# A change to a kernel

A Trainium2 kernel in raw Bass. Each change is traced through the code before it is run; then its result is given, and at the end why.

## The inputs

From the reference program:

~~~python
D_MODEL = 1024
BATCH = 1
SEQ = 512
DEPTH = 1
DEC_BATCH = 1
DEC_SEQ = 32
PAST_LEN = 256
CHUNK = 64
Q_BLOCK = 128
HEAD_DIM = 64
N_HEADS_A = 8
N_HEADS_B = 8
WIDTH_A = N_HEADS_A * HEAD_DIM
WIDTH_B = N_HEADS_B * HEAD_DIM
IDX_HEADS = 8
IDX_DIM = 64
TOPK_MAX = 256
ROPE_THETA = 500000.0
EPS = 1e-6
NEG_INF = -1e30
D_IN = 4 * WIDTH_A + IDX_HEADS * IDX_DIM + IDX_DIM + IDX_HEADS + 4 * WIDTH_B + 2 * D_MODEL
kernel_name = "dsa_stickbreaking_gated_hybrid_step"
_drawn_inputs = setup_inputs
def setup_inputs(seed: int = 0) -> dict:
    key = jax.random.key(seed)
    ks = jax.random.split(key, 16)
    nrm = lambda k, shape, scale: jax.random.normal(k, shape, jnp.float32) * scale
    return {
        "x_prompt": nrm(ks[0], (BATCH, SEQ, D_MODEL), 1.0),
        "x_sample": nrm(ks[1], (DEC_BATCH, DEC_SEQ, D_MODEL), 1.0),
        "cache_a_k": nrm(ks[2], (DEPTH, DEC_BATCH, PAST_LEN, N_HEADS_A, HEAD_DIM), 1.0),
        "cache_a_v": nrm(ks[3], (DEPTH, DEC_BATCH, PAST_LEN, N_HEADS_A, HEAD_DIM), 1.0),
        "cache_idx_k": nrm(ks[4], (DEPTH, DEC_BATCH, PAST_LEN, IDX_DIM), 1.0),
        "cache_b_k": nrm(ks[5], (DEPTH, DEC_BATCH, PAST_LEN, N_HEADS_B, HEAD_DIM), 1.0),
        "cache_b_v": nrm(ks[6], (DEPTH, DEC_BATCH, PAST_LEN, N_HEADS_B, HEAD_DIM), 1.0),
        "norm_g": 1.0 + nrm(ks[7], (DEPTH, D_MODEL), 0.02),
        "w_in": nrm(ks[8], (DEPTH, D_MODEL, D_IN), D_MODEL ** -0.5),
        "q_norm_g": 1.0 + nrm(ks[9], (DEPTH, HEAD_DIM), 0.02),
        "k_norm_g": 1.0 + nrm(ks[10], (DEPTH, HEAD_DIM), 0.02),
        "idx_k_norm_g": 1.0 + nrm(ks[11], (DEPTH, IDX_DIM), 0.02),
        "w_a_out": nrm(ks[12], (DEPTH, WIDTH_A, D_MODEL), WIDTH_A ** -0.5),
        "w_b_out": nrm(ks[13], (DEPTH, WIDTH_B, D_MODEL), WIDTH_B ** -0.5),
        "w_o": nrm(ks[14], (DEPTH, D_MODEL, D_MODEL), D_MODEL ** -0.5),
    }
def setup_inputs(seed=0):
    import zlib
    import numpy as np
    out = dict(_drawn_inputs(seed))
    spreads = {}
    factors = {'cache_b_k': 3.033, 'norm_g': 2.844, 'q_norm_g': 8.0, 'idx_k_norm_g': 2.759}
    for name, (base, spread) in spreads.items():
        noise = np.random.default_rng([zlib.crc32(name.encode()), seed]).standard_normal(out[name].shape)
        drawn = base * np.exp(spread * noise) if base else spread * noise
        out[name] = __import__('jax').numpy.asarray(drawn.astype(out[name].dtype))
    for name, factor in factors.items():
        out[name] = (out[name] * factor).astype(out[name].dtype)
    return out
~~~

## The kernel

This version passes the check below. Parts that the changes do not touch are left out, as marked.

~~~python
from contextlib import ExitStack
import numpy as np
import concourse.bass as bass
from concourse import mybir
F32 = mybir.dt.float32
F32R = mybir.dt.float32r
BF16 = mybir.dt.bfloat16
ALU = mybir.AluOpType
ACT = mybir.ActivationFunctionType
AX = mybir.AxisListType
P = 128
D = 1024
KC = D // P
SEQ, DEC, PAST = 512, 32, 256
NT = SEQ + DEC
HALF_NT = NT // 2
H, HD = 8, 64
PAIRS = H // 2
W = H * HD
# ... lines 20 to 24 left out
KEYS = SEQ + SKEYS
EPS = 1e-6
NEG = -1e30
TAKEN = -3e38
ROT = HD // 4
HR = ROT // 2
UC = 256
TILES = [(0, P), (P, P), (2 * P, P), (3 * P, P), (SEQ, DEC)]
QA, KA, VA, UA, QI = (W * i for i in range(5))
KI = QI + W
# ... lines 35 to 39 left out
KW = HD + H
FIRST = KW + W
FIRST_AT = NT + 1
# ... lines 43 to 45 left out
KIND = {"vb": "tm", "ka": "tm", "qa": "tm", "va": "tm", "kb": "fm", "qb": "fm", "ub": "fm", "ua": "fm"}
COL = {"vb": VB, "kb": KB, "qb": QB, "ka": KA, "qa": QA, "va": VA, "ua": UA, "ub": UB}
UNITS = [(n, KIND[n[:2]]) for n in ("vb0", "vb1", "ka0", "ka1", "kb0", "kb1", "qb0", "qb1", "ub0", "qa0", "qa1", "ub1",
                                    "ua0", "ua1", "va0", "va1")]
N_PROJ = len(UNITS)
EARLY_GATES = 2
# ... lines 52 to 54 left out
FAST = [f"gate{d}" for d in range(3, D // P)]
# ... lines 56 to 58 left out
U = {name: i for i, (name, _) in enumerate(UNITS)}
GROUPS = []
# ... lines 61 to 105 left out
    elif _g in PRE_B:
        BANK.append((6, 7, 2, 3)[PRE_B.index(_g) % 4])
    elif _g in B_FILL:
        BANK.append((7, 2, 3)[B_FILL.index(_g) % 3])
    elif _g in POST_B:
        BANK.append((7, 6)[POST_B.index(_g) % 2])
    elif _g in A_FILL:
# ... lines 113 to 118 left out
    return sum(1 for k in range(g + 1) if ON_ACT[k] == act)
# ... lines 120 to 124 left out
def unit_cols(u):
    return 2 * EC * P if UNITS[u][1] == "mix" else KC * UC
# ... lines 127 to 133 stand in the diff
    return sum(UNITS[v][1] == "tm" for v in range(U[name] + 1))
def big_index(u):
    return sum(kind != "mix" for _, kind in UNITS[:u])
ITEMS = ([("iq", p) for p in range(PAIRS)] + [("ik", 0), ("is", 0)]
# ... lines 138 to 144 left out
SUM_FIRST = 6
DOTS = [(h, b) for b in SCORED[:3] for h in range(H)] + [(0, "s"), (4, "s")]
# ... lines 147 to 153 stand in the diff
QUARTER = KC * UC // 4
SLOT = 7 * QUARTER
PRODUCTS = [("p1", "b11", "x11", "a"), ("p5", "t1", "s1", "b"), ("p6", "t2", "s2", "a"), ("p3", "b22", "s4", "b"),
# ... lines 157 to 162 stand in the diff
def build(nc, x_kw_qi, cache_a_k, cache_a_v, cache_idx_k, cache_b_k, cache_b_v, q_norm_g, k_norm_g,
          idx_k_norm_g, rope_const, w_units, w_mixes,
          y_fm, new_a_k_p, new_a_v_p, new_idx_k_p, new_b_k_fm, new_b_v_p,
          new_a_k_s, new_a_v_s, new_idx_k_s, new_b_v_s):
    with ExitStack() as ctx:
        place = [(nc.sbuf_base + 63) // 64 * 64]
        def sb_at(name, cols, dt, at):
            return nc.alloc_sbuf_tensor_at(name, [P, cols], dt, offset=at)
        def sb(name, cols, dt=F32):
            at = place[0]
            place[0] += (4 * cols + 31) // 32 * 32
            return sb_at(name, cols, dt, at)
        def sem(name):
            return ctx.enter_context(nc.semaphore(name))
# ... lines 177 to 182 stand in the diff
        whi = by(2, sb("whi", 2 * KC * UC, F32R)[:, :])
        wlo = by(2, sb("wlo", 2 * KC * UC, F32R)[:, :])
        at_v = place[0]
        vals = by(7, sb("vals", 7 * W)[:, :])
        at_q = place[0]
# ... lines 188 to 191 left out
        at_tm = place[0]
# ... lines 193 to 197 left out
        at_wk = place[0]
# ... lines 199 to 254 left out
        v_flat = sb_at("gates_v", 7 * W, F32, at_v)[:, :]
        gates = ([by(2, wk_flat[:, c:c + 2 * NT]) for c in (4096, 4096 + 2 * NT, 0, 2 * NT, 4 * NT)]
                 + [by(2, v_flat[:, c:c + 2 * NT]) for c in (0, 2 * NT, 4 * NT)])
        ohi_a = by(PAIRS, sb_at("ohi_a", PAIRS * NT, F32R, at_tm)[:, :])
# ... lines 259 to 265 stand in the diff
            s_hi[n] = by(KC // 2, sb_at(f"{n}_hi", half_x, F32R, at_tm + 8 * k * half_x)[:, :])
            s_lo[n] = by(KC // 2, sb_at(f"{n}_lo", half_x, F32R, at_tm + 8 * k * half_x + 4 * half_x)[:, :])
        s_sum = {n: by(KC // 2, v) for n, v in (("s1", wk_flat[:, 4096:4096 + half_x]),
                                                ("s2", wk_flat[:, 4096 + half_x:4096 + 2 * half_x]),
                                                ("s4", q_flat[:, PAIRS * NT:PAIRS * NT + half_x]),
                                                ("s3", q_flat[:, PAIRS * NT + half_x:PAIRS * NT + 2 * half_x]))}
        assert at_tm + 24 * half_x <= at_wk
        for n, c, h in (("x11", 0, 0), ("x12", 4, 0), ("s3", 0, 1), ("x22", 4, 1)):
# ... lines 274 to 279 stand in the diff
        assert at_q + 8 * SLOT <= at_tm and at_whi + 8 * SLOT <= at_v
        PS = ctx.enter_context(nc.psum_tensor("PS", [P, 8 * 512], F32))
        ps = by(8, PS[:, :])
        flat = PS[:, :]
        x_in = [sem(f"x_in{c}") for c in range(KC)]
        f_in, x0_in, x_hi0 = sem("f_in"), sem("x0_in"), sem("x_hi0")
        raw_ready = [sem("raw_ready0"), sem("raw_ready1")]
        const_in, cache_i_in, cache_bk_in, cache_bv_in, cache_ak_in, cache_av_in, res_in = (
            sem(n) for n in ("const_in", "cache_i_in", "cache_bk_in", "cache_bv_in", "cache_ak_in", "cache_av_in",
                             "res_in"))
        w_hi, w_lo, const_ready = (sem(n) for n in ("w_hi", "w_lo", "const_ready"))
        x_sq, x_added, x_ss, x_mean, x_rs = (sem(n) for n in ("x_sq", "x_added", "x_ss", "x_mean", "x_rs"))
        x_hi, x_lo, f_hi, f_lo, x_st = (sem(n) for n in ("x_hi", "x_lo", "f_hi", "f_lo", "x_st"))
        f_hi0, chunk_done, xs_scaled, xn_hi, xn_lo = (
            sem(n) for n in ("f_hi0", "chunk_done", "xs_scaled", "xn_hi", "xn_lo"))
        kw_done, kw_raw_out, qi_done, qi_out, qi_rows = (
            sem(n) for n in ("kw_done", "kw_raw_out", "qi_done", "qi_out", "qi_rows"))
        r_wide_ready, rb_done, rb_out = (sem(n) for n in ("r_wide_ready", "rb_done", "rb_out"))
        sample_rows, group_done, group_act, group_dve = (
            sem(n) for n in ("sample_rows", "group_done", "group_act", "group_dve"))
        kw_tr, kw_out, ki_ss, ki_rs, i_rows = (sem(n) for n in ("kw_tr", "kw_out", "ki_ss", "ki_rs", "i_rows"))
        item_done, item_hi, item_lo, item_out = (sem(n) for n in ("item_done", "item_hi", "item_lo", "item_out"))
        dot_done, relu_done, acc_done = (sem(n) for n in ("dot_done", "relu_done", "acc_done"))
        topk_step, bias_done, bias_rep = (sem(n) for n in ("topk_step", "bias_done", "bias_rep"))
        k_rows, q_rows = sem("k_rows"), sem("q_rows")
        squared, summed_up, rooted, neg_done = (sem(n) for n in ("squared", "summed_up", "rooted", "neg_done"))
        z_begun, z_done, sig_done, scan_done, a_done, at_done, at_out, pv_done, pv_out = (
            sem(n) for n in ("z_begun", "z_done", "sig_done", "scan_done", "a_done", "at_done", "at_out", "pv_done", "pv_out"))
        lg_done, mx_done, e_done, p_done, pt_done, pt_out, av_done, av_out = (
            sem(n) for n in ("lg_done", "mx_done", "e_done", "p_done", "pt_done", "pt_out", "av_done", "av_out"))
        u_sig, o_hi, o_lo, q_turned = (sem(n) for n in ("u_sig", "o_hi", "o_lo", "q_turned"))
        gates_done, gates_sig, mix_done, mix_used, mixed, m_hi, m_lo = (
            sem(n) for n in ("gates_done", "gates_sig", "mix_done", "mix_used", "mixed", "m_hi", "m_lo"))
        s_summed, s_high, s_low, s3_moved, s3_high, s3_low = (
# ... lines 314 to 324 stand in the diff
        def rows_s(ap):
            return ap.rearrange("a b s h d -> (a b s) (h d)") if len(ap.shape) == 5 else ap.rearrange("a b s d -> (a b s) d")
        def halved(h):
            return slice(HALF_NT * h, HALF_NT * (h + 1))
# ... lines 329 to 338 left out
        def gates_counted(d, f):
            return 2 * (d - EARLY_GATES) + f + 1
        block = ctx.enter_context(nc.Block())
        @block.sync
# ... lines 343 to 354 stand in the diff
                if c >= 2:
                    sp.wait_ge(x_in[max(c - 3, 0)], 16)
                sp.dma_start(stage(c), x_kw_qi[c]).then_inc(x_in[c], 16)
            load_unit("vb0")
            sp.dma_start(rope, rope_const).then_inc(const_in, 16)
            sp.dma_start(gk[:, 0, :], q_norm_g).then_inc(const_in, 16)
            sp.dma_start(gk[:, 1, :], k_norm_g).then_inc(const_in, 16)
            sp.dma_start(gk[:, 2, :], idx_k_norm_g).then_inc(const_in, 16)
            load_unit("vb1")
            sp.dma_start(past_i, cache_idx_k).then_inc(cache_i_in, 16)
# ... lines 365 to 367 left out
            sp.dma_start(vals[:, 4:6, :], rows_p(cache_b_v)).then_inc(cache_bv_in, 16)
# ... lines 369 to 394 left out
            sp.dma_start(kT[:, :, SEQ:SEQ + PAST], cache_a_k).then_inc(cache_ak_in, 16)
            load_unit("gate0")
            sp.wait_ge(pv_done, N_STEPS)
            sp.dma_start(vals[:, 4:6, :], rows_p(cache_a_v)).then_inc(cache_av_in, 16)
            load_unit("gate1")
            sp.wait_ge(sample_rows, sample_units("va1"))
            group_out_wait(sp, LAST_GROUP[U["va1"]])
            sp.dma_start(rows_p(new_a_v_p), vals[:, 0:4, :]).then_inc(st_va, 16)
            sp.dma_start(rows_s(new_a_v_s), vals[0:DEC, 6, :]).then_inc(st_va, 16)
# ... lines 404 to 418 stand in the diff
                sp.wait_ge(s, 32)
        @block.tensor
        def _(pe):
            PASSES = ((0, 0), (0, 1), (1, 0))
            xpart, wpart, fpart = (xhi, xlo), (whi, wlo), (fhi, flo)
# ... lines 424 to 444 left out
            for b in range(2):
                mm = pe.matmul(ps[0:2 * DEC, 4, :], xst[:, 0, :], fpart[b][:, 0, KW:FIRST], start=(b == 0), stop=False)
            mm.then_inc(chunk_done, 1)
            for c in range(1, KC):
                pe.wait_ge(x_lo, c + 1)
                pe.wait_ge(f_lo, c + 1)
                for h in range(2):
                    for k, (a, b) in enumerate(PASSES):
                        mm = pe.matmul(ps[0:KW, 6 + h, 0:HALF_NT], fpart[b][:, c, 0:KW], xpart[a][:, c, halved(h)],
# ... lines 454 to 469 left out
                for t, (t0, n) in enumerate(TILES[0:4]):
                    for k, (a, b) in enumerate(PASSES):
                        mm = pe.matmul(ps[:, t, :], xpart[a][:, c, t0:t0 + n], fpart[b][:, c, KW:FIRST],
# ... lines 473 to 480 left out
                for b in range(2):
                    mm = pe.matmul(ps[0:2 * DEC, 4, :], xst[:, c, :], fpart[b][:, c, KW:FIRST],
# ... lines 483 to 744 left out
            def fast_gate(i):
                banks = FAST_BANKS[i % 2]
                for n, form, block_, b in PRODUCTS:
                    part = [form in p for p in PARTS].index(True)
# ... lines 749 to 776 left out
                    opens = n in ("p1", "p5", "p2")
                    for c in range(KC // 2):
                        for k, (a, w) in enumerate(PASSES):
                            mm = pe.matmul(ps[:, banks[b], 0:HALF_NT], weights_of(i, form, w)[:, c, :],
# ... lines 781 to 785 left out
            mpart = (mhi, mlo)
            def o_of(part, br, c):
                return olo[:, PAIRS * br + c, :] if part else (ohi_b if br else ohi_a)[:, c, :]
            def mix(d):
                uu = U[f"mix{d}"]
                pe.wait_ge(w_lo, direct_index(uu) + 1)
                if d == 0:
                    pe.wait_ge(f_dve, 3 * len(FAST))
                elif d == 1:
                    pe.wait_ge(f_act, 4 * len(FAST))
                else:
                    pe.wait_ge(mix_used, d - 1)
                for br in (1, 0):
                    for h in range(2):
                        k = 0
                        for c in range(EC):
                            if d == 0 and h == 0:
                                pe.wait_ge(o_lo, PAIRS * (1 - br) + c + 1)
                            for a, b in PASSES:
                                mm = pe.matmul(ps[:, MIX_BANK[d] + 2 * br + h, 0:HALF_NT],
# ... lines 806 to 837 stand in the diff
            def link(ins):
                chain[0] += 1
                ins.then_inc(act_chain, 1)
                act.wait_ge(act_chain, chain[0])
            def w_high(name):
                uu = U[name]
                act.wait_ge(raw_ready[uu % 2], raw_count(uu))
                if uu >= 2:
                    v = uu - 2
                    kind, d = UNITS[v][1], UNITS[v][0][3:]
                    if v < GROUPED:
                        act.wait_ge(group_done, LAST_GROUP[v] + 1)
# ... lines 850 to 860 stand in the diff
            for c in range(KC):
                if c == 0:
                    act.wait_ge(x0_in, 16)
                    act.activation(xhi[:, 0, halved(0)], x_of(0)[:, halved(0)], ACT.Copy, scale=gain_of(0)).then_inc(x_hi0, 1)
# ... lines 865 to 868 left out
                if c == 0:
                    act.activation(xhi[:, 0, halved(1)], x_of(0)[:, halved(1)], ACT.Copy, scale=gain_of(0)).then_inc(x_hi, 1)
# ... lines 871 to 913 left out
            def evacuate(g):
                uu, part = GROUPS[g]
# ... lines 916 to 1129 left out
            def fast_high(i, part):
# ... lines 1131 to 1141 left out
                first = PARTS[part][0]
                o, n = QUARTER * FORMS[first], QUARTER * len(PARTS[part])
                if first in QUAD:
                    src = raw[:, uu % 2, QUARTER * QUAD[first]:QUARTER * QUAD[first] + n]
                else:
                    act.wait_ge(t_done, 3 * i + (1 if first == "t1" else 3))
                    src = slots_t[i % 2][:, o:o + n]
# ... lines 1149 to 1169 left out
            for i in range(len(FAST)):
# ... lines 1171 to 1182 left out
                taken(i, "p4", 0, 1)
                if i < EARLY_GATES:
                    group_out_wait(act, LAST_GROUP[U[f"gate{i}"]])
                    act.activation(gates[i], gates[i], ACT.Sigmoid).then_inc(gates_sig, 2)
                act.wait_ge(f_dve, 3 * i + 3)
# ... lines 1188 to 1199 stand in the diff
            def link(ins):
                chain[0] += 1
                ins.then_inc(dve_chain, 1)
                dve.wait_ge(dve_chain, chain[0])
            def w_low(name):
# ... lines 1205 to 1211 stand in the diff
                    dve.wait_ge(f_in, 16)
                    dve.tensor_copy(fhi[:, 0, :], first_of(0)).then_inc(f_hi0, 1)
                    dve.wait_ge(x_hi0, 1)
                dve.wait_ge(x_hi, c + 1)
                dve.scalar_tensor_tensor(xlo[:, c, :], x_of(c), gain_of(c), xhi[:, c, :].bitcast(F32),
                                         ALU.mult, ALU.subtract).then_inc(x_lo, 1)
# ... lines 1218 to 1221 left out
                dve.tensor_tensor(flo[:, c, :], first_of(c), fhi[:, c, :].bitcast(F32), ALU.subtract).then_inc(f_lo, 1)
# ... lines 1223 to 1561 left out
                dve.tensor_copy(s3_sum, s_sum["s3"]).then_inc(s3_moved, 1)
# ... lines 1563 to 1573 left out
                dve.tensor_tensor(t["t2"], q[QUAD["b22"]], t["t1"], ALU.subtract).then_inc(t_done, 1)
                dve.wait_ge(t_done, 2)
                dve.tensor_tensor(t["t4"], q[QUAD["b21"]], t["t2"], ALU.subtract).then_inc(t_done, 1)
# ... lines 1577 to 1602 left out
            def fast_low(i, part):
# ... lines 1604 to 1606 left out
                uu, first = U[FAST[i]], PARTS[part][0]
                o, n = QUARTER * FORMS[first], QUARTER * len(PARTS[part])
                lo, hi = slots_lo[i % 2][:, o:o + n], slots_hi[i % 2][:, o:o + n].bitcast(F32)
                if first in QUAD:
                    src = raw[:, uu % 2, QUARTER * QUAD[first]:QUARTER * QUAD[first] + n]
                else:
                    src = slots_t[i % 2][:, o:o + n]
# ... lines 1614 to 1620 left out
            dve.tensor_tensor(s_lo["s3"], s3_sum, s_hi["s3"].bitcast(F32), ALU.subtract).then_inc(s3_low, 1)
# ... lines 1622 to 1632 left out
            def weight_sums(i):
# ... lines 1634 to 1642 left out
                both = slots_t[i % 2][:, QUARTER * FORMS["t1"]:QUARTER * (FORMS["t1"] + 2)]
# ... lines 1644 to 1646 left out
                dve.tensor_tensor(t["t2"], q[QUAD["b22"]], t["t1"], ALU.subtract).then_inc(t_done, 1)
                dve.wait_ge(t_done, 3 * i + 2)
                dve.tensor_tensor(t["t4"], q[QUAD["b21"]], t["t2"], ALU.subtract).then_inc(t_done, 1)
            for i in range(len(FAST)):
# ... lines 1651 to 1654 left out
                added(i, "p3", 3, 1, 0)
                next_low(i, 2)
                added(i, "p7", 2, 1, 1)
                if i >= 1:
                    o_low(i - 1)
                next_low(i, 3)
# ... lines 1661 to 1689 stand in the diff
            def link(ins):
                chain[0] += 1
                ins.then_inc(pool_chain, 1)
                pool.wait_ge(pool_chain, chain[0])
# ... lines 1694 to 1757 left out
            for t in range(N_STEPS + 2):
# ... lines 1759 to 1761 left out
                for k in range(2):
                    filled(mine[k])
                    if Q_SQUARE + 2 <= 2 * t + k < Q_SQUARE + 7:
# ... lines 1765 to 1770 stand in the diff
         (1, 1, SEQ, H, HD), (1, 1, SEQ, H, HD), (1, 1, SEQ, HD), (P, PAIRS, NT), (1, 1, SEQ, H, HD),
         (1, 1, DEC, H, HD), (1, 1, DEC, H, HD), (1, 1, DEC, HD), (1, 1, DEC, H, HD)]
def rope_tables():
    half = HR
    freq = np.float32(500000.0) ** (-np.arange(half, dtype=np.float32) / np.float32(half))
    pos = np.zeros((5, P), np.float32)
# ... lines 1777 to 1782 left out
def by_partition(w):
    rows, cols = w.shape
    return w.reshape(rows // P, P, cols).transpose(1, 0, 2)
def laid_out(inputs):
    w_in, w_a, w_b, w_o = (np.asarray(inputs[n])[0] for n in ("w_in", "w_a_out", "w_b_out", "w_o"))
    tokens = np.concatenate([np.asarray(inputs["x_prompt"])[0], np.asarray(inputs["x_sample"])[0]], axis=0)
    gains = np.asarray(inputs["norm_g"]).reshape(D, 1)
    first = np.concatenate([gains, tokens.T, w_in[:, KI:KI + KW], w_in[:, QI:QI + W]], axis=1)
    units = []
    for name, kind in UNITS:
        if kind in ("tm", "fm"):
            c = COL[name[:2]] + UC * int(name[2])
            units.append(by_partition(w_in[:, c:c + UC]))
        elif kind == "fast":
            c = P * int(name[4:])
            a, b = (by_partition(w_in[:, k + c:k + c + P]) for k in (GA, GB))
            units.append(np.concatenate([a[:, 0:4], b[:, 0:4], b[:, 4:8], a[:, 4:8]], axis=1).reshape(P, KC, UC))
        elif kind == "gate":
            c = P * int(name[4:])
# ... lines 1802 to 1808 stand in the diff
    index_keys = np.asarray(inputs["cache_idx_k"])[0, 0].T
    mixes = [by_partition(np.concatenate([w[:, P * d:P * d + P] for w in (w_a, w_b)], axis=0)) for d in range(D // P)]
    return {"x_kw_qi": first.reshape(KC, P, CHUNK_COLS), "w_units": np.stack(units).reshape(len(units), P, KC * UC),
            "w_mixes": np.stack(mixes).reshape(D // P, P, 2 * EC * P), "rope_const": rope_tables(),
            "cache_a_k": keys("cache_a_k"), "cache_b_k": keys("cache_b_k"),
            "cache_idx_k": np.concatenate([index_keys, index_keys], axis=0)}
def kernel(**inputs):
# ... lines 1816 to 1820 left out
    for name in _INS:
# ... lines 1822 to 1828 left out
        args.append(nc.dram_tensor(f"in_{name}", a.shape, mybir.dt.from_np(a.dtype), kind="ExternalInput").ap())
    for i, shape in enumerate(_OUTS):
        args.append(nc.dram_tensor(f"out_{i}", shape, F32, kind="ExternalOutput").ap())
# ... lines 1832 to 1836 left out
    _, a_k, a_v, i_k, _, b_v, a_k_s, a_v_s, i_k_s, b_v_s = outs
# ... lines 1838 to 1840 left out
~~~

## The check

Each version is built for the chip and then run in the instruction-level simulator with its race detector on. The run must end, and the outputs must be finite and agree with the reference within bounds. A version can fail by a data race, a semaphore race, a deadlock, NaN or inf, wrong values, a read of memory that it has not written, or a refusal by the build. The simulator fills memory that was never written with NaN and refuses most reads of bytes that still belong to an earlier tile.

## Change 1, to the kernel above

~~~diff
--- before.py
+++ after.py
@@ -127,7 +127,7 @@
 def raw_count(u):
     return 16 * (u // 2 + 1)
 def direct_index(u):
-    return sum(kind != "fast" for _, kind in UNITS[:u])
+    return sum(kind not in ("fast", "out") for _, kind in UNITS[:u])
 def fast_index(u):
     return sum(kind == "fast" for _, kind in UNITS[:u])
 def sample_units(name):
@@ -147,7 +147,6 @@
 DOT_BANKS = 4
 ROUNDS = {3: TOPK_P // 8, 2: TOPK_P // 8, 1: TOPK_P // 8, "s": TOPK_S // 8}
 MIX_BANK = [4, 0, 4, 0, 4, 0, 4, 0]
-OUT_BANK = [4, 5, 6, 7, 0, 1, 2, 3]
 FORMS = {"b11": 0, "t1": 1, "t3": 2, "t2": 3, "t4": 4, "b22": 5, "b21": 6}
 QUAD = {"b11": 0, "b12": 1, "b22": 2, "b21": 3}
 PARTS = [("b11",), ("t1", "t3"), ("t2", "t4"), ("b22", "b21")]
@@ -157,6 +156,27 @@
             ("p7", "t3", "s3", "a"), ("p2", "b21", "x12", "c"), ("p4", "t4", "x22", "a")]
 AT = {n: k + 1 for k, (n, _, _, _) in enumerate(PRODUCTS)}
 SUM_STEPS = (0, 1, 3)
+OUTS = D // UC
+K_HALVES = ((0, 1, 4, 5), (2, 3, 6, 7))
+M_FORMS = ("s1", "s2", "s4", "s3")
+LAST_SUMS = {"s3": 1, "s1": 2, "s2": 3, "s4": 4}
+FIRST_OUT = [("p1", "b11", "x11", "a"), ("p2", "b21", "x12", "c"), ("p4", "t4", "x22", "d"), ("p5", "t1", "s1", "b"),
+             ("p6", "t2", "s2", "a"), ("p3", "b22", "s4", "b"), ("p7", "t3", "s3", "a")]
+OUT_BANKS = [{"a": 4, "b": 5, "c": 6, "d": 7}, {"a": 0, "b": 1, "c": 2}]
+FIRST_TAKEN = [("p1", 0, 0), ("p2", 0, 0), ("p4", 0, 1), ("p5", 1, 1), ("p6", 1, 0), ("p3", 1, 0), ("p7", 0, 1), ("p7", 1, 1)]
+LATER_TAKEN = [("p1", 0, 0), ("p5", 1, 1), ("p6", 1, 0), ("p3", 1, 0), ("p7", 1, 1), ("p2", 0, 0), ("p4", 0, 1)]
+def out_products(o):
+    return PRODUCTS if o else FIRST_OUT
+def out_taken(o):
+    return LATER_TAKEN if o else FIRST_TAKEN
+def taken_by(o, k):
+    return (len(FIRST_TAKEN) + len(LATER_TAKEN) * (o - 1) if o else 0) + k + 1
+def product_at(o, product):
+    return len(PRODUCTS) * o + [n for n, _, _, _ in out_products(o)].index(product) + 1
+def taken_last(o, product):
+    return taken_by(o, max(k for k, (n, _, _) in enumerate(out_taken(o)) if n == product))
+def m_form(pair, form):
+    return len(M_FORMS) * pair + M_FORMS.index(form) + 1
 FAST_BANKS = [{"a": 0, "b": 2, "c": 4}, {"a": 1, "b": 3, "c": 5}]
 def n_keys(b):
     return SKEYS if b == "s" else P * (b + 1)
@@ -177,6 +197,7 @@
         def by(c, ap):
             return ap.rearrange("p (c n) -> p c n", c=c)
         xhi = by(KC, sb("xhi", KC * NT, F32R)[:, :])
+        at_xlo = place[0]
         xlo = by(KC, sb("xlo", KC * NT, F32R)[:, :])
         raw = by(2, sb("raw", 2 * KC * UC)[:, :])
         at_whi = place[0]
@@ -259,7 +280,7 @@
         ohi_b = by(PAIRS, sb_at("ohi_b", PAIRS * NT, F32R, at_bias)[:, :])
         olo = by(2 * PAIRS, sb_at("olo", 2 * PAIRS * NT, F32R, at_o)[:, :])
         mhi, mlo = xhi, xlo
-        res = by(KC, sb_at("res", KC * NT, F32, at_q)[:, :])
+        res = [gates[d] for d in (0, 1, 4, 5)]
         half_x = KC // 2 * HALF_NT
         s_hi, s_lo = {}, {}
         for k, n in enumerate(("s1", "s2", "s4")):
@@ -274,6 +295,13 @@
             s_hi[n] = xhi[:, c:c + KC // 2, HALF_NT * h:HALF_NT * (h + 1)]
             s_lo[n] = xlo[:, c:c + KC // 2, HALF_NT * h:HALF_NT * (h + 1)]
         s3_sum = by(KC // 2, bias[:, 0:half_x])
+        s1_at = [at_wk + 4 * NT, at_wk + 12 * NT, at_v + 12 * NT, at_v + 20 * NT]
+        s1_hi = [sb_at(f"ms1_hi{k}", HALF_NT, F32R, at)[:, :] for k, at in enumerate(s1_at)]
+        s1_lo = [sb_at(f"ms1_lo{k}", HALF_NT, F32R, at + 4 * HALF_NT)[:, :] for k, at in enumerate(s1_at)]
+        s1_sum = [sb_at(f"ms1_sum{k}", HALF_NT, F32, at + 4 * HALF_NT)[:, :] for k, at in enumerate(s1_at)]
+        x_sum_place = by(KC, sb_at("ms3_sum", KC * NT, F32, at_xlo)[:, :])
+        s_raw = {n: by(KC // 2, sb_at(f"m{n}_sum", half_x, F32, at_tm + 8 * k * half_x + 4 * half_x)[:, :])
+                 for k, n in ((1, "s2"), (2, "s4"))}
         slots_hi = [sb_at(f"slot_hi{k}", SLOT, F32R, at)[:, :] for k, at in enumerate((at_q, at_whi))]
         slots_lo = [sb_at(f"slot_lo{k}", SLOT, F32R, at + 4 * SLOT)[:, :] for k, at in enumerate((at_q, at_whi))]
         slots_t = [sb_at(f"slot_t{k}", SLOT, F32, at + 4 * SLOT)[:, :] for k, at in enumerate((at_q, at_whi))]
@@ -314,11 +342,36 @@
             sem(n) for n in ("s_summed", "s_high", "s_low", "s3_moved", "s3_high", "s3_low"))
         t_done, f_hi_done, f_lo_done, f_done, f_act, f_dve, f_sig = (
             sem(n) for n in ("t_done", "f_hi_done", "f_lo_done", "f_done", "f_act", "f_dve", "f_sig"))
-        y_done, y_out = sem("y_done"), sem("y_out")
+        out_raw = [sem("out_raw0"), sem("out_raw1")]
+        yt_done, y_hi_done, y_lo_first, y_lo_done, y_done, y_added = (
+            sem(n) for n in ("yt_done", "y_hi_done", "y_lo_first", "y_lo_done", "y_done", "y_added"))
+        ms_summed, ms_last, ms_high, ms_low = (sem(n) for n in ("ms_summed", "ms_last", "ms_high", "ms_low"))
         st_ki, st_kb, st_vb, st_ka, st_va, st_y = (sem(n) for n in ("st_ki", "st_kb", "st_vb", "st_ka", "st_va", "st_y"))
         act_chain, dve_chain, pool_chain = sem("act_chain"), sem("dve_chain"), sem("pool_chain")
         def wview(buf, uu):
             return by(2 * EC if UNITS[uu][1] == "mix" else KC, buf[:, uu % 2, 0:unit_cols(uu)])
+        def raw_of(uu):
+            n, d = unit_cols(uu), UNITS[uu][0][3:]
+            if UNITS[uu][1] == "mix":
+                return raw[:, 0, n * (int(d) % 2):n * (int(d) % 2 + 1)]
+            if UNITS[uu][1] == "out":
+                return raw[:, 1 - int(d) % 2, :]
+            return raw[:, uu % 2, 0:n]
+        def m_block(part, block_, k):
+            if block_ == "s1":
+                return (s1_hi, s1_lo)[part][k]
+            if block_ in ("s2", "s4"):
+                return (s_hi, s_lo)[part][block_][:, k, :]
+            half, h = {"x11": (0, 0), "x12": (1, 0), "x22": (1, 1), "s3": (0, 1)}[block_]
+            return (mhi, mlo)[part][:, K_HALVES[half][k], halved(h)]
+        def m_sum(form, k):
+            if form == "s1":
+                return s1_sum[k]
+            if form == "s3":
+                return x_sum_place[:, K_HALVES[0][k], halved(1)]
+            return s_raw[form][:, k, :]
+        def m_raw(half, k, h):
+            return gates[K_HALVES[half][k]][:, 0, halved(h)]
         def rows_p(ap):
             ap = ap.rearrange("a b s h d -> (a b s) (h d)") if len(ap.shape) == 5 else ap.rearrange("a b s d -> (a b s) d")
             return ap.rearrange("(t p) n -> p t n", p=P)
@@ -343,12 +396,33 @@
         def _(sp):
             def load_unit(name):
                 uu = U[name]
-                if uu >= 2 and UNITS[uu - 2][1] == "fast":
+                if name == "mix1":
+                    sp.wait_ge(f_lo_done, len(PARTS) * (len(FAST) - 1))
+                elif uu >= 2 and UNITS[uu - 2][1] == "fast":
                     sp.wait_ge(f_lo_done, len(PARTS) * (fast_index(uu - 2) + 1))
                 elif uu >= 2:
                     sp.wait_ge(w_lo, direct_index(uu - 2) + 1)
                 src = w_mixes[int(name[3:])] if UNITS[uu][1] == "mix" else w_units[big_index(uu)]
-                sp.dma_start(raw[:, uu % 2, 0:unit_cols(uu)], src).then_inc(raw_ready[uu % 2], 16)
+                sp.dma_start(raw_of(uu), src).then_inc(raw_ready[uu % 2], 16)
+            def load_out(o):
+                uu = U[f"out{o}"]
+                if o == 0:
+                    sp.wait_ge(f_lo_done, len(PARTS) * len(FAST))
+                elif o == 1:
+                    sp.wait_ge(w_lo, direct_index(U["mix7"]) + 1)
+                elif o == 2:
+                    sp.wait_ge(y_lo_first, len(PARTS))
+                else:
+                    sp.wait_ge(y_lo_done, len(PARTS) * (o - 2))
+                sp.dma_start(raw_of(uu), w_units[big_index(uu)]).then_inc(out_raw[o % 2], 16)
+            def load_res(o):
+                if o < 3:
+                    sp.wait_ge(ms_summed, o + 1)
+                else:
+                    sp.wait_ge(ms_last, len(M_FORMS))
+                sp.wait_ge(m_lo, (1, 2, 5, 6)[o])
+                e = UC // P * o
+                sp.dma_start(res[o], x_kw_qi.rearrange("c p n -> p c n")[:, e:e + UC // P, 1:FIRST_AT]).then_inc(res_in, 16)
             sp.dma_start(stage(0)[:, 0:1 + HALF_NT], x_kw_qi[0][:, 0:1 + HALF_NT]).then_inc(x0_in, 16)
             sp.dma_start(stage(0)[:, 1 + HALF_NT:FIRST_AT], x_kw_qi[0][:, 1 + HALF_NT:FIRST_AT]).then_inc(x_in[0], 16)
             for c in range(1, KC):
@@ -404,15 +478,23 @@
             sp.wait_ge(bias_done, 1)
             for r in range(4):
                 sp.dma_start(bias_r[32 * r:32 * r + 32, :], bias_s[0:DEC, :]).then_inc(bias_rep, 16)
-            for name, _ in UNITS[U["gate2"]:]:
+            for name, _ in UNITS[U["gate2"]:U["mix2"]]:
                 load_unit(name)
-                if name == "mix2":
-                    sp.wait_ge(f_done, len(PRODUCTS) * len(FAST))
-                    sp.dma_start(res, x_kw_qi.rearrange("c p n -> p c n")[:, :, 1:FIRST_AT]).then_inc(res_in, 16)
-            for g in range(2 * KC):
-                e, h = divmod(g, 2)
-                sp.wait_ge(y_out, g + 1)
-                sp.dma_start(y_fm[:, e, halved(h)], res[:, e, halved(h)]).then_inc(st_y, 16)
+            load_out(0)
+            for name, _ in UNITS[U["mix2"]:U["out0"]]:
+                load_unit(name)
+            load_res(0)
+            load_res(1)
+            load_out(2)
+            load_out(1)
+            load_res(2)
+            load_res(3)
+            load_out(3)
+            for o in range(OUTS):
+                seen = {(f, h): k for k, (_, f, h) in enumerate(out_taken(o))}
+                for (f, h), k in sorted(seen.items(), key=lambda v: v[1]):
+                    sp.wait_ge(y_added, taken_by(o, k))
+                    sp.dma_start(y_fm[:, UC // P * o + f, halved(h)], res[o][:, f, halved(h)]).then_inc(st_y, 16)
             sp.wait_ge(st_y, 16 * 2 * KC)
             sp.wait_ge(st_kb, 16)
             for s in (st_ki, st_vb, st_ka, st_va):
@@ -806,32 +888,53 @@
                                                wview(wpart[b], uu)[:, EC * br + c, :],
                                                o_of(a, br, c)[:, halved(h)], start=(k == 0), stop=(k == 11))
                                 k += 1
-                mm.then_inc(mix_done, 1)
+                        if br == 0 or h == 1:
+                            mm.then_inc(mix_done, 1)
             for d in range(D // P):
                 mix(d)
-            def out_group(g, chunks):
-                e, h = divmod(g, 2)
-                uu = U[f"out{e // 2}"]
-                for c in chunks:
-                    for a, b in PASSES:
-                        mm = pe.matmul(ps[:, OUT_BANK[g % 8], 0:HALF_NT], wview(wpart[b], uu)[:, c, P * (e % 2):P * (e % 2) + P],
-                                       mpart[a][:, c, halved(h)], start=(c + a + b == 0), stop=(c == KC - 1 and a == 1))
-                return mm
-            pe.wait_ge(mix_used, D // P - 1)
-            pe.wait_ge(m_lo, D // P - 1)
-            pe.wait_ge(w_lo, direct_index(U["out0"]) + 1)
-            for g in range(3):
-                out_group(g, range(KC - 1))
-            pe.wait_ge(m_lo, D // P)
-            for g in range(3):
-                out_group(g, [KC - 1]).then_inc(y_done, 1)
-            pe.wait_ge(mix_used, D // P)
-            for g in range(3, 2 * KC):
-                if g % 4 == 0:
-                    pe.wait_ge(w_lo, direct_index(U[f"out{g // 4}"]) + 1)
-                if g >= 8:
-                    pe.wait_ge(y_out, g - 7)
-                out_group(g, range(KC)).then_inc(y_done, 1)
+            def out(o):
+                banks = OUT_BANKS[o % 2]
+                for n, form, block_, b in out_products(o):
+                    part = [form in p for p in PARTS].index(True)
+                    if o == 0:
+                        pe.wait_ge(y_lo_first, (0, 2, 3, 1)[part] + 1)
+                    else:
+                        pe.wait_ge(y_lo_done, len(PARTS) * (o - 1) + (0, 2, 3, 1)[part] + 1)
+                    if n == "p1":
+                        if o >= 2:
+                            pe.wait_ge(y_added, taken_by(o - 1, -1))
+                        else:
+                            pe.wait_ge(mix_used, D // P - 1 + o)
+                    elif n in ("p5", "p2") and o >= 2:
+                        pe.wait_ge(y_added, taken_last(o - 2, "p3" if n == "p5" else "p2"))
+                    elif n == "p6":
+                        pe.wait_ge(y_added, taken_last(o, "p1"))
+                    elif n == "p3":
+                        pe.wait_ge(y_added, taken_last(o, "p5"))
+                    elif n == "p7":
+                        pe.wait_ge(y_added, taken_last(o, "p6"))
+                    elif n == "p4" and o >= 1:
+                        pe.wait_ge(y_added, taken_last(o, "p7"))
+                    opens = n in ("p1", "p5", "p2") or b == "d"
+                    for c in range(KC // 2):
+                        if o == 0:
+                            if n == "p1" and c == 0:
+                                pe.wait_ge(m_lo, D // P - 1)
+                            elif n == "p2" and c == KC // 2 - 1:
+                                pe.wait_ge(m_lo, D // P)
+                            elif n == "p4" and c == KC // 2 - 1:
+                                pe.wait_ge(m_lo, D // P + 1)
+                            elif block_ in M_FORMS:
+                                pe.wait_ge(ms_low, m_form(c, block_))
+                        for k, (a, w) in enumerate(PASSES):
+                            q = QUARTER * FORMS[form]
+                            wt = by(KC // 2, (slots_hi, slots_lo)[w][o % 2][:, q:q + QUARTER])
+                            mm = pe.matmul(ps[:, banks[b], 0:HALF_NT], wt[:, c, :], m_block(a, block_, c),
+                                           start=(opens and c + k == 0), stop=(c == KC // 2 - 1 and k == 2),
+                                           skip_group_check=True)
+                    mm.then_inc(y_done, 1)
+            for o in range(OUTS):
+                out(o)
         @block.scalar
         def _(act):
             chain = [0]
@@ -850,11 +953,9 @@
                     elif kind == "fast":
                         act.wait_ge(f_done, len(PRODUCTS) * (len(FAST) - 1))
                     elif kind == "mix":
-                        act.wait_ge(mix_done, int(d) + 1)
-                    else:
-                        act.wait_ge(y_done, 4 * (int(d) + 1))
+                        act.wait_ge(mix_done, 3 * (int(d) + 1))
                 n = unit_cols(uu)
-                act.activation(whi[:, uu % 2, 0:n], raw[:, uu % 2, 0:n], ACT.Copy).then_inc(w_hi, 1)
+                act.activation(whi[:, uu % 2, 0:n], raw_of(uu), ACT.Copy).then_inc(w_hi, 1)
             act.dma_start(first_of(0), x_kw_qi[0][:, FIRST_AT:CHUNK_COLS]).then_inc(f_in, 16)
             act.wait_ge(const_ready, 2)
             act.activation(mx[:, 0:2], unity, ACT.Square)
@@ -1188,12 +1289,53 @@
                 act.wait_ge(f_act, 4 * i + 4)
                 g = gates[EARLY_GATES + 1 + i]
                 act.activation(g, g, ACT.Sigmoid).then_inc(f_sig, 1)
+            def out_high(o, part):
+                uu = U[f"out{o}"]
+                first = PARTS[part][0]
+                q, n = QUARTER * FORMS[first], QUARTER * len(PARTS[part])
+                if part == 0:
+                    act.wait_ge(out_raw[o % 2], 16 * (o // 2 + 1))
+                    if o == 0:
+                        act.wait_ge(f_done, len(PRODUCTS) * len(FAST))
+                    elif o == 1:
+                        act.wait_ge(mix_done, 3 * D // P)
+                    else:
+                        act.wait_ge(y_done, len(PRODUCTS) * (o - 1))
+                if first in QUAD:
+                    src = raw_of(uu)[:, QUARTER * QUAD[first]:QUARTER * QUAD[first] + n]
+                else:
+                    act.wait_ge(yt_done, 3 * o + (1 if first == "t1" else 3))
+                    src = slots_t[o % 2][:, q:q + n]
+                act.activation(slots_hi[o % 2][:, q:q + n], src, ACT.Copy).then_inc(y_hi_done, 1)
+            def sum_high_m(pair):
+                for form in M_FORMS:
+                    if pair < 3:
+                        act.wait_ge(ms_summed, pair + 1)
+                    else:
+                        act.wait_ge(ms_last, LAST_SUMS[form])
+                    act.activation(m_block(0, form, pair), m_sum(form, pair), ACT.Copy).then_inc(ms_high, 1)
             for d in range(D // P):
+                if d == D // P - 1:
+                    for h in range(2):
+                        act.wait_ge(mixed, d + 1 + h)
+                        act.activation(mhi[:, d, halved(h)], gates[d][:, 0, halved(h)], ACT.Copy).then_inc(m_hi, 1)
+                        if h == 0:
+                            sum_high_m(2)
+                    sum_high_m(3)
+                    break
                 act.wait_ge(mixed, d + 1)
-                act.activation(mhi[:, d, :], gates[d][:, 0, :], ACT.Copy).then_inc(m_hi, 1)
-                w_high(f"mix{d + 2}" if d + 2 < D // P else f"out{d + 2 - D // P}")
-            for o in range(2, D // UC):
-                w_high(f"out{o}")
+                n = HALF_NT if d in K_HALVES[0] else NT
+                act.activation(mhi[:, d, 0:n], gates[d][:, 0, 0:n], ACT.Copy).then_inc(m_hi, 1)
+                if d + 2 < D // P:
+                    w_high(f"mix{d + 2}")
+                if d in (1, 2):
+                    for part in ((0, 3), (1, 2))[d - 1]:
+                        out_high(0, part)
+                elif d in (4, 5):
+                    sum_high_m(d - 4)
+            for o in range(1, OUTS):
+                for part in (0, 3, 1, 2):
+                    out_high(o, part)
         @block.vector
         def _(dve):
             chain = [0]
@@ -1205,7 +1347,7 @@
                 uu = U[name]
                 dve.wait_ge(w_hi, direct_index(uu) + 1)
                 n = unit_cols(uu)
-                dve.tensor_tensor(wlo[:, uu % 2, 0:n], raw[:, uu % 2, 0:n], whi[:, uu % 2, 0:n].bitcast(F32),
+                dve.tensor_tensor(wlo[:, uu % 2, 0:n], raw_of(uu), whi[:, uu % 2, 0:n].bitcast(F32),
                                   ALU.subtract).then_inc(w_lo, 1)
             def x_low(c):
                 if c == 0:
@@ -1661,29 +1803,126 @@
                 added(i, "p2", 1, 0, 0)
             for c in range(PAIRS, 2 * PAIRS):
                 o_low(c)
-            for d in range(D // P):
-                dve.wait_ge(mix_done, d + 1)
+            def sum_low_m(pair, form):
+                dve.wait_ge(ms_high, m_form(pair, form))
+                dve.tensor_tensor(m_block(1, form, pair), m_sum(form, pair), m_block(0, form, pair).bitcast(F32),
+                                  ALU.subtract).then_inc(ms_low, 1)
+            def sum_m(form):
+                k = KC // 2 - 1
+                a, b, op = {"s3": (m_raw(0, k, 0), m_raw(0, k, 1), ALU.subtract),
+                            "s1": (m_raw(0, k, 1), m_raw(1, k, 1), ALU.add),
+                            "s2": (m_sum("s1", k), m_raw(0, k, 0), ALU.subtract),
+                            "s4": (m_raw(1, k, 0), m_sum("s2", k), ALU.subtract)}[form]
+                if form != "s3":
+                    dve.wait_ge(ms_last, LAST_SUMS[form] - 1)
+                dve.tensor_tensor(m_sum(form, k), a, b, op).then_inc(ms_last, 1)
+            def m_low(d, lo, hi, count):
+                dve.wait_ge(m_hi, count)
+                dve.tensor_tensor(mlo[:, d, lo:hi], gates[d][:, 0, lo:hi], mhi[:, d, lo:hi].bitcast(F32),
+                                  ALU.subtract).then_inc(m_lo, 1)
+            def gated(d, f, h):
+                g = gates[d][:, f, :]
+                bank = MIX_BANK[d] + 2 * f
+                if h is None:
+                    v, z = by(2, g), ps[:, bank:bank + 2, 0:HALF_NT]
+                else:
+                    v, z = g[:, halved(h)], ps[:, bank + h, 0:HALF_NT]
+                return dve.tensor_tensor(v, v, z, ALU.mult)
+            for d in range(D // P - 1):
+                dve.wait_ge(mix_done, 3 * d + 1)
                 if d <= EARLY_GATES:
                     dve.wait_ge(gates_sig, 2 * (EARLY_GATES + 1))
                 else:
                     dve.wait_ge(f_sig, d - EARLY_GATES)
-                for f in range(2):
-                    v = by(2, gates[d][:, f, :])
-                    last = dve.tensor_tensor(v, v, ps[:, MIX_BANK[d] + 2 * f:MIX_BANK[d] + 2 * f + 2, 0:HALF_NT], ALU.mult)
-                last.then_inc(mix_used, 1)
+                gated(d, 1, None)
+                dve.wait_ge(mix_done, 3 * d + 3)
+                gated(d, 0, None).then_inc(mix_used, 1)
                 dve.wait_ge(mix_used, d + 1)
                 dve.tensor_tensor(gates[d][:, 0, :], gates[d][:, 0, :], gates[d][:, 1, :], ALU.add).then_inc(mixed, 1)
-                dve.wait_ge(m_hi, d + 1)
-                dve.tensor_tensor(mlo[:, d, :], gates[d][:, 0, :], mhi[:, d, :].bitcast(F32), ALU.subtract).then_inc(m_lo, 1)
-                w_low(f"mix{d + 2}" if d + 2 < D // P else f"out{d + 2 - D // P}")
-            dve.wait_ge(res_in, 16)
-            for g in range(2 * KC):
-                e, h = divmod(g, 2)
-                dve.wait_ge(y_done, g + 1)
-                v = res[:, e, halved(h)]
-                dve.tensor_tensor(v, v, ps[:, OUT_BANK[g % 8], 0:HALF_NT], ALU.add).then_inc(y_out, 1)
-                if g % 4 == 3 and g // 4 + 2 < D // UC:
-                    w_low(f"out{g // 4 + 2}")
+                m_low(d, 0, HALF_NT if d in K_HALVES[0] else NT, d + 1)
+                if d + 2 < D // P:
+                    w_low(f"mix{d + 2}")
+                if d in (4, 5):
+                    for form in M_FORMS:
+                        sum_low_m(d - 4, form)
+            d = D // P - 1
+            dve.wait_ge(mix_done, 3 * d + 1)
+            dve.wait_ge(f_sig, d - EARLY_GATES)
+            link(gated(d, 1, None))
+            dve.wait_ge(mixed, d)
+            sum_m("s3")
+            for h in range(2):
+                dve.wait_ge(mix_done, 3 * d + 2 + h)
+                ins = gated(d, 0, h)
+                if h == 0:
+                    link(ins)
+                else:
+                    ins.then_inc(mix_used, 1)
+                    dve.wait_ge(mix_used, d + 1)
+                dve.tensor_tensor(gates[d][:, 0, halved(h)], gates[d][:, 0, halved(h)], gates[d][:, 1, halved(h)],
+                                  ALU.add).then_inc(mixed, 1)
+                if h == 0:
+                    m_low(d, 0, HALF_NT, d + 1)
+            dve.wait_ge(mixed, d + 2)
+            for form in ("s1", "s2", "s4"):
+                sum_m(form)
+            m_low(d, HALF_NT, NT, d + 2)
+            for form in M_FORMS:
+                sum_low_m(2, form)
+            def out_added(o, k):
+                n, f, h = out_taken(o)[k]
+                dve.wait_ge(y_done, product_at(o, n))
+                if k == 0:
+                    dve.wait_ge(res_in, 16 * (o + 1))
+                before = [j for j in range(k) if out_taken(o)[j][1:] == (f, h)]
+                if before:
+                    dve.wait_ge(y_added, taken_by(o, before[-1]))
+                bank = OUT_BANKS[o % 2][[b for m, _, _, b in out_products(o) if m == n][0]]
+                v = res[o][:, f, halved(h)]
+                dve.tensor_tensor(v, v, ps[:, bank, 0:HALF_NT], ALU.add).then_inc(y_added, 1)
+            def out_low(o, j):
+                if o >= OUTS:
+                    return
+                part = (0, 3, 1, 2)[j]
+                dve.wait_ge(y_hi_done, len(PARTS) * o + j + 1)
+                uu, first = U[f"out{o}"], PARTS[part][0]
+                q, n = QUARTER * FORMS[first], QUARTER * len(PARTS[part])
+                if part == 1:
+                    dve.wait_ge(yt_done, 3 * o + 2)
+                if first in QUAD:
+                    src = raw_of(uu)[:, QUARTER * QUAD[first]:QUARTER * QUAD[first] + n]
+                else:
+                    src = slots_t[o % 2][:, q:q + n]
+                dve.tensor_tensor(slots_lo[o % 2][:, q:q + n], src, slots_hi[o % 2][:, q:q + n].bitcast(F32),
+                                  ALU.subtract).then_inc(y_lo_done, 1)
+            sum_low_m(3, "s1")
+            out_added(0, 0)
+            sum_low_m(3, "s2")
+            out_added(0, 1)
+            sum_low_m(3, "s4")
+            sum_low_m(3, "s3")
+            out_added(0, 2)
+            out_low(1, 0)
+            out_added(0, 3)
+            out_low(1, 1)
+            out_added(0, 4)
+            out_low(1, 2)
+            out_added(0, 5)
+            out_low(1, 3)
+            out_added(0, 6)
+            out_added(0, 7)
+            for o in range(1, OUTS):
+                out_added(o, 0)
+                out_low(o + 1, 0)
+                out_added(o, 1)
+                out_low(o + 1, 1)
+                out_added(o, 2)
+                out_added(o, 3)
+                out_low(o + 1, 2)
+                out_added(o, 4)
+                out_low(o + 1, 3)
+                out_added(o, 5)
+                out_added(o, 6)
         @block.gpsimd
         def _(pool):
             chain = [0]
@@ -1765,6 +2004,48 @@
                         roots(2 * t + k - Q_SQUARE + 3)
             for g in POST_B + A_FILL[:5]:
                 filled(g)
+            def out_sums(o):
+                uu = U[f"out{o}"]
+                pool.wait_ge(out_raw[o % 2], 16 * (o // 2 + 1))
+                if o == 0:
+                    pool.wait_ge(f_done, len(PRODUCTS) * len(FAST))
+                elif o == 1:
+                    pool.wait_ge(mix_done, 3 * D // P)
+                else:
+                    pool.wait_ge(y_done, len(PRODUCTS) * (o - 1))
+                q = [raw_of(uu)[:, QUARTER * k:QUARTER * (k + 1)] for k in range(4)]
+                t = {n: slots_t[o % 2][:, QUARTER * FORMS[n]:QUARTER * (FORMS[n] + 1)] for n in ("t1", "t2", "t4")}
+                both = slots_t[o % 2][:, QUARTER * FORMS["t1"]:QUARTER * (FORMS["t1"] + 2)]
+                pool.tensor_tensor(both, raw_of(uu)[:, QUARTER:3 * QUARTER], raw_of(uu)[:, 0:2 * QUARTER],
+                                   ALU.subtract).then_inc(yt_done, 1)
+                pool.wait_ge(yt_done, 3 * o + 1)
+                pool.tensor_tensor(t["t2"], q[QUAD["b22"]], t["t1"], ALU.subtract).then_inc(yt_done, 1)
+                pool.wait_ge(yt_done, 3 * o + 2)
+                pool.tensor_tensor(t["t4"], q[QUAD["b21"]], t["t2"], ALU.subtract).then_inc(yt_done, 1)
+            def first_low(j):
+                part = (0, 3, 1, 2)[j]
+                pool.wait_ge(y_hi_done, j + 1)
+                first = PARTS[part][0]
+                q, n = QUARTER * FORMS[first], QUARTER * len(PARTS[part])
+                if first in QUAD:
+                    src = raw_of(U["out0"])[:, QUARTER * QUAD[first]:QUARTER * QUAD[first] + n]
+                else:
+                    src = slots_t[0][:, q:q + n]
+                pool.tensor_tensor(slots_lo[0][:, q:q + n], src, slots_hi[0][:, q:q + n].bitcast(F32),
+                                   ALU.subtract).then_inc(y_lo_first, 1)
+            def pair_sums(k):
+                pool.wait_ge(mixed, K_HALVES[1][k] + 1)
+                link(pool.tensor_tensor(m_sum("s1", k), m_raw(0, k, 1), m_raw(1, k, 1), ALU.add))
+                link(pool.tensor_tensor(m_sum("s2", k), m_sum("s1", k), m_raw(0, k, 0), ALU.subtract))
+                pool.tensor_tensor(m_sum("s4", k), m_raw(1, k, 0), m_sum("s2", k), ALU.subtract)
+                pool.tensor_tensor(m_sum("s3", k), m_raw(0, k, 0), m_raw(0, k, 1), ALU.subtract).then_inc(ms_summed, 1)
+            out_sums(0)
+            for j in range(len(PARTS)):
+                first_low(j)
+            for k in range(KC // 2 - 1):
+                pair_sums(k)
+            for o in range(1, OUTS):
+                out_sums(o)
 _INS = ["x_kw_qi", "cache_a_k", "cache_a_v", "cache_idx_k", "cache_b_k", "cache_b_v", "q_norm_g", "k_norm_g",
         "idx_k_norm_g", "rope_const", "w_units", "w_mixes"]
 _OUTS = [(P, KC, NT),
@@ -1802,7 +2083,9 @@
             units.append(by_partition(np.concatenate([w_in[:, GA + c:GA + c + P], w_in[:, GB + c:GB + c + P]], axis=1)))
         elif kind == "out":
             c = UC * int(name[3:])
-            units.append(by_partition(w_o[:, c:c + UC]))
+            a, b = (by_partition(w_o[:, k:k + P]) for k in (c, c + P))
+            low, high = (list(k) for k in K_HALVES)
+            units.append(np.concatenate([a[:, low], b[:, low], b[:, high], a[:, high]], axis=1).reshape(P, KC, UC))
     def keys(name):
         rows = np.asarray(inputs[name])[0, 0]
         return rows.reshape(PAST, PAIRS, 2, HD).transpose(2, 3, 1, 0).reshape(P, PAIRS, PAST)
~~~

### Trace

1. Hunks in order.
 - `direct_index` leaves out "out" units.
 - `OUT_BANK` goes; product, bank and taken tables arrive.
 - `at_xlo` is saved; `res` becomes four gates tiles; `s1_at`, `ms3_sum` and `s_raw` alias old bytes.
 - `y_out` goes; `out_raw`, `y_*` and `ms_*` semaphores come.
 - `raw_of` puts all mixes in `raw[:, 0]`, and out units in either half.
 - SP: new wait for mix1, `load_out`, `load_res`, new store loop.
 - PE: three `mix_done` per mix, and seven products per out unit.
 - ACT, DVE and Pool: sums, highs and lows for these.
 - Host: the out weights are reordered in quarters.

2. Raw slots. A mix has 1024 columns, so even and odd mixes share `raw[:, 0]`. With five FAST units ending just before mix0, mix0 waits for gate6's lows. mix1 waits `len(PARTS) * (len(FAST) - 1)` = 16, again gate6's lows, and gate6 was the last occupant of half 0. out0 takes half 1 after `f_lo_done` 20, gate7's lows. out1 takes half 0 after mix7's `w_lo`; out2 follows `y_lo_first` 4; out3 follows `y_lo_done` 4. The bytes are ordered.

3. Does that wait also order the semaphore? mix1 follows gate7 by two, so both increment the same `raw_ready[uu % 2]`. Formerly `f_lo_done` 20 proved gate7's data consumed before mix1's load was issued. Now 16 proves only gate6's. SP may issue mix1 with gate7's load still in flight, and gate7's wait for `raw_count` can be met partly by mix1's increments. The consumer in `fast_high` has its raw wait in left-out lines, but `w_high` shows that form, `act.wait_ge(raw_ready[uu % 2], raw_count(uu))`. This stays open; step 10 seeks the same pattern wholly in print.

4. Slots 0 and 1. out0 writes slot 0 after `f_done` 35, covering gate7. out1 writes over whi/wlo after `mix_done` 24. Per mix the increments come after br1 h1, br0 h0 and br0 h1: three, so 24 means all eight. out2 waits `y_done` 7, out3 14. In-place t1 is overwritten only after `yt_done` 3o+2 on DVE; for out0 Pool does it itself, after t2 has read it. This closes.

5. Aliases. NT is 544. `s1_at[0]` is column NT of wk, gates[2] f=1; then gates[3], gates[6] and gates[7], f=1. Each is written after that gate's addition: Pool waits `mixed` 3, 4, 7, and DVE waits 9 for the last. `s_raw` lies on s_lo of s2 and s4; by `mixed` 3 the in-order PE has passed every fast product. `ms3_sum` lies on xlo's second halves of rows 0, 1, 4, 5, where `m_low` writes first halves only. No stale byte is read.

6. Counts for the last mixes. `m_lo` gives 1..7 for d=0..6, 8 for d=7 h0, 9 for h1. p1 needs rows 0, 1, 4, 5, half 0: 7 covers them. p2's last row needs 8 and p4's needs 9; both match. `ms_low` goes s1, s2, s4, s3 per pair, so pair 3's s1 is 13; DVE, ACT and `m_form` agree. `ms_last` goes s3=1, s1=2, s2=3, s4=4, as `LAST_SUMS` says.

7. PSUM. out0 uses banks 4 to 7 after `mix_used` 7, while mix7 lies in 0 to 3. out1 uses 0 to 2 after 8. p6 waits `y_added` 1, p3 waits 4, p7 waits 5, so the partial sums are read before being extended. out2's p1 waits `taken_by(1, -1)` = 8, all of out0; out3 waits 15. Values: a runs p1, p1+p6, p1+p6+p7, and b runs p5, p5+p3. Tile (1,0) receives p1+p6+p5+p3; tile (1,1) receives p5+p1+p6+p7; (0,1) receives that a plus p4. First and later forms agree.

8. Does anything hang? ACT at d=4 needs `ms_summed` 1, which needs Pool past `first_low(3)`, needing `y_hi_done` 4, given by ACT at d=1 and 2. ACT at d=7 needs `ms_summed` 3, hence `mixed` 7, given. `load_res(3)` needs `ms_last` 4 and `load_out(3)` needs out1's lows; DVE reaches those after `out_added(0, 0)` to `(0, 6)`, needing only `res_in` 16. The stores count 4 × 4 = 16. No cycle appears.

9. `out_raw` as a count: out2 is issued after out0's readers finished, and out3 after out1's lows, which follow Pool's sums. Each load on one semaphore is thus ordered behind the previous wait. Closed by `y_lo_first` 4 and `y_lo_done` 4.

10. `res_in`: four loads increment it by 16 each, and DVE waits `dve.wait_ge(res_in, 16 * (o + 1))`. Is load 1 issued only after load 0 has landed, or after DVE's wait for 16? `load_res(1)` waits `ms_summed` 2 and `m_lo` 2, neither of which depends on `res_in`. DVE reaches the wait for 16 in `out_added(0, 0)`, after the last mix's sums. Loads 0 and 1 go out back to back on SP. The Trainium skill's DMA page says completion is not FIFO per issuing engine, and that two DMAs in flight on one semaphore can meet `>= 16` before the first has fully landed. So 16 can be made of both loads' increments, and DVE may add onto `res[0]` bytes not yet landed. Loads 2 and 3 repeat this at 32 and 48. The last wait, 64, is sound.

11. Weighing. Buffers, banks, counts and product algebra hold on the printed lines. Two places let a wait be met by different loads' increments: `res_in` at 16, 32 and 48, fully printed, and probably `raw_ready` for gate7 against mix1. Nothing in the order closes `res_in`; a checker treating one queue's DMAs as ordered would let it by. The forecast is a semaphore race, with data read before landing as its consequence.

Verdict before the run: it fails with a semaphore race (chance of passing: 27 in 100).

### Result

The version failed with a semaphore race.

~~~text
SemaphoreRace: SP (I-225) increments semaphore 112:raw_ready1 from 192 to 208 and is not ordered after DVE (I-6616)'s wait for it >= 192, which can be met by SP (I-221) (incremented it to 192) and also by this update: on hardware the wait may pass after either.
~~~

## Trying a fix

Step 3 left this fault open: I-221 is gate7's load (`raw_count` 192), I-225 mix1's (208), and I-6616 DVE's wait for gate7. Step 10 found the same slip in `res_in`. In both places SP must wait for the previous load before issuing the next.

~~~diff
--- before.py
+++ after.py
@@ -399,4 +399,5 @@
                 if name == "mix1":
                     sp.wait_ge(f_lo_done, len(PARTS) * (len(FAST) - 1))
+                    sp.wait_ge(raw_ready[uu % 2], raw_count(uu - 2))
                 elif uu >= 2 and UNITS[uu - 2][1] == "fast":
                     sp.wait_ge(f_lo_done, len(PARTS) * (fast_index(uu - 2) + 1))
@@ -422,4 +423,5 @@
                     sp.wait_ge(ms_last, len(M_FORMS))
                 sp.wait_ge(m_lo, (1, 2, 5, 6)[o])
+                sp.wait_ge(res_in, 16 * o)
                 e = UC // P * o
                 sp.dma_start(res[o], x_kw_qi.rearrange("c p n -> p c n")[:, e:e + UC // P, 1:FIRST_AT]).then_inc(res_in, 16)
~~~

SP now issues mix1 only after gate7's 16 increments have arrived, so the increments to 208 follow those that the wait for 192 counted. The `res_in` loads follow each other likewise at 16, 32 and 48. Every awaited load is issued earlier on SP, so no cycle appears, and no count or byte moves. mix1 may still load before gate7's lows. A second fault hidden in left-out lines is the main risk. Chance of passing: 77 in 100.

The patched version passed the check.

The run confirms the two waits together; neither hunk was tried alone, and no chip ran it. This is a cure. mix1 gives up overlap with gate7's load, and the `res_in` loads with each other. "SP must wait for the previous load" is too strong: a semaphore for each load would serve. That I-221 loads gate7 rests on the left-out unit list. No other printed place needs mending.

## Why change 1 failed

An increment that a wait does not count is safe if ordered after the wait, or after the increments that it counted. The patch supplies the second order; the Trainium skill's DMA page gives the reason. Before the change, `f_lo_done`, raised by DVE after its raw wait (both in left-out lines), gave the first, and `res_in` had one load. A chip could read old bytes where gate7's weights have not yet landed; this was not run.

The trace in hindsight. Step 3 left the reported fault open, resting on the unprinted fast raw wait and on the unit order, which the counts fit. It looked to ACT's wait in `fast_high`; the message names DVE's. The verdict leaned on step 10's `res_in`, which the message does not name. By the skill's rule that is a second real fault. The patched version mends it, though no run showed it alone.

Step 8 is false: "DVE reaches those after `out_added(0, 0)` to `(0, 6)`"; `ms_last` 4 comes before `out_added(0, 0)`, and out1's last low follows `out_added(0, 5)`, its first `out_added(0, 2)`. Also "needing only `res_in` 16" is false: each `out_added` waits on `y_done`, some on `y_added`. Its no-cycle result stands.

Step 11's remark about a checker that trusts queue order was a guess.

To carry over. When a DMA's wait is relaxed to match the bytes it now writes, or one load becomes several on one semaphore, check also the order on the semaphore that it shares: for each wait that does not count the load, it must come after that wait or after the increments that the wait counts. A semaphore of its own also serves. For mix1 the buffer halves stayed safe while the count did not.
